# A change to a kernel

A Trainium2 kernel in raw Bass. Each change is traced through the code before it is run; then its result is given, and at the end why.

## The inputs

From the reference program:

~~~python
D_MODEL = 2048
BATCH = 1
SEQ = 512
DEPTH = 2
DEC_BATCH = 8
DEC_SEQ = 4
PAST_LEN = 2048
PAGE_SIZE = 128
WINDOW = 128
ATT_HEAD_DIM = 64
ATT_Q_HEADS = D_MODEL // ATT_HEAD_DIM
ATT_KV_HEADS = 8
ATT_GROUP = ATT_Q_HEADS // ATT_KV_HEADS
ATT_INNER = ATT_Q_HEADS * ATT_HEAD_DIM
ATT_KV_WIDTH = ATT_KV_HEADS * ATT_HEAD_DIM
ATT_BLOCK = WINDOW
ATT_IN_COLS = ATT_INNER + 2 * ATT_KV_WIDTH + ATT_INNER
M_HEADS = 8
M_DV = D_MODEL // M_HEADS
M_DK = M_DV // 2
M_QK_WIDTH = M_HEADS * M_DK
M_INNER = M_HEADS * M_DV
M_CHUNK = 64
M_IN_COLS = 2 * M_QK_WIDTH + 3 * M_INNER + 2 * M_HEADS
N_ATT_LAYERS = (DEPTH + 1) // 2
N_MLSTM_LAYERS = DEPTH // 2
NORM_EPS = 1e-6
kernel_name = "hybrid_swa_sink_mlstm_sandwich_adaln_step"
_drawn_inputs = setup_inputs
def setup_inputs(seed: int = 0) -> dict:
    key = jax.random.key(seed)
    ks = jax.random.split(key, 24)
    f32 = jnp.float32
    w_buf = min(WINDOW, PAST_LEN)
    nrm = lambda k, shape, s=1.0: (jax.random.normal(k, shape, f32) * s).astype(f32)
    b_if_i = nrm(ks[18], (N_MLSTM_LAYERS, M_HEADS), 0.1)
    b_if_f = jnp.broadcast_to(jnp.linspace(3.0, 6.0, M_HEADS, dtype=f32), (N_MLSTM_LAYERS, M_HEADS)) \
        + nrm(ks[19], (N_MLSTM_LAYERS, M_HEADS), 0.1)
    return {
        "x_prompt": nrm(ks[0], (BATCH, SEQ, D_MODEL)),
        "x_sample": nrm(ks[1], (DEC_BATCH, DEC_SEQ, D_MODEL)),
        "c_prompt": nrm(ks[2], (BATCH, D_MODEL)),
        "c_sample": nrm(ks[3], (DEC_BATCH, D_MODEL)),
        "cache_k": nrm(ks[4], (N_ATT_LAYERS, DEC_BATCH, w_buf, ATT_KV_HEADS, ATT_HEAD_DIM)),
        "cache_v": nrm(ks[5], (N_ATT_LAYERS, DEC_BATCH, w_buf, ATT_KV_HEADS, ATT_HEAD_DIM)),
        "state_C": nrm(ks[6], (N_MLSTM_LAYERS, DEC_BATCH, M_HEADS, M_DK, M_DV)),
        "state_n": nrm(ks[7], (N_MLSTM_LAYERS, DEC_BATCH, M_HEADS, M_DK)),
        "state_m": nrm(ks[8], (N_MLSTM_LAYERS, DEC_BATCH, M_HEADS)),
        "w_ada": nrm(ks[9], (DEPTH, D_MODEL, 3 * D_MODEL), 0.5 * D_MODEL ** -0.5),
        "b_ada": nrm(ks[10], (DEPTH, 3 * D_MODEL), 0.02),
        "g_pre": 1.0 + nrm(ks[11], (DEPTH, D_MODEL), 0.02),
        "g_post": 1.0 + nrm(ks[12], (DEPTH, D_MODEL), 0.02),
        "w_in_attn": nrm(ks[13], (N_ATT_LAYERS, D_MODEL, ATT_IN_COLS), D_MODEL ** -0.5),
        "sinks": nrm(ks[14], (N_ATT_LAYERS, ATT_Q_HEADS), 0.5),
        "w_out_attn": nrm(ks[15], (N_ATT_LAYERS, ATT_INNER, D_MODEL), ATT_INNER ** -0.5),
        "w_in_mlstm": nrm(ks[16], (N_MLSTM_LAYERS, D_MODEL, M_IN_COLS), D_MODEL ** -0.5),
        "b_if_mlstm": jnp.concatenate([b_if_i, b_if_f], axis=-1),
        "g_head_mlstm": 1.0 + nrm(ks[20], (N_MLSTM_LAYERS, M_HEADS, M_DV), 0.02),
        "w_out_mlstm": nrm(ks[17], (N_MLSTM_LAYERS, M_INNER, D_MODEL), M_INNER ** -0.5),
    }
def setup_inputs(seed=0):
    import zlib
    import numpy as np
    out = dict(_drawn_inputs(seed))
    spreads = {}
    factors = {'g_post': 5.008, 'g_head_mlstm': 8.0}
    for name, (base, spread) in spreads.items():
        noise = np.random.default_rng([zlib.crc32(name.encode()), seed]).standard_normal(out[name].shape)
        drawn = base * np.exp(spread * noise) if base else spread * noise
        out[name] = __import__('jax').numpy.asarray(drawn.astype(out[name].dtype))
    for name, factor in factors.items():
        out[name] = (out[name] * factor).astype(out[name].dtype)
    return out
~~~

## The kernel

This version passes the check below. Parts that the changes do not touch are left out, as marked.

~~~python
from contextlib import ExitStack
import numpy as np
import concourse.bass as bass
from concourse import mybir
F32 = mybir.dt.float32
F32R = mybir.dt.float32r
ALU = mybir.AluOpType
ACT = mybir.ActivationFunctionType
AX = mybir.AxisListType.X
ds = bass.ds
P = 128
D = 2048
KT = D // P
TP = 512
NB, ND = 8, 4
TS = NB * ND
T = TP + TS
# ... lines 18 to 20 left out
QH, KVH, HD = 32, 8, 64
GR = 4
MH, DK, DV = 8, 128, 256
# ... lines 24 to 43 left out
SQ_PARTS = {(5, 1): range(0, 4), (5, 3): range(4, 8), (6, 1): range(8, 12), (6, 3): range(12, KT)}
STRIPS = 4
RING = 4
PIECES = [(kg, t) for kg in range(4) for t in range(5)]
# ... lines 48 to 58 stand in the diff
    c[:, C_ONE:C_ONE + P] = 1.0
    slopes = (2.0 ** (-8.0 * np.arange(1, QH + 1) / QH)).astype(np.float32)
    c[:, C_SLP:C_SLP + QH] = slopes
    p = np.arange(P)
# ... lines 63 to 76 left out
    j = np.arange(NB * WIN)[None, :]
    dc = t + WIN - j % WIN
    c[:, C_NEGS:C_NEGS + 1024] = np.where((j // WIN == b) & (dc < WIN), -dc, BIG)
    j = np.arange(TS)[None, :]
    dn = t - j % ND
    c[:, C_NEGS + 1024:C_NEGS + 1056] = np.where((j // ND == b) & (dn >= 0), -dn, BIG)
    s, t = np.arange(P)[:, None], np.arange(P)[None, :]
# ... lines 84 to 90 stand in the diff
    out = {}
    for name, size in sizes:
        out[name] = (at, size)
        at += size
    assert at <= ARENA, at
    return out
UW = offsets([(f"strip{i}", SW) for i in range(RING)])
XW = offsets([("x", KT * T), ("sq", 2 * T), ("r", T), ("vec", P)])
# ... lines 99 to 108 stand in the diff
    n = base + c * per + k
    return n if r is None else r * per + n
def fixed(eng, value):
# ... lines 112 to 114 left out
        self.eng, self.sem, self.base, self.k, self.it, self.per = eng, sem, 0, 0, (None, 0), 0
# ... lines 116 to 120 left out
        self.base, self.k, self.it, self.per = self.base + self.k, 0, (reg, 0), per
    def leave(self, iters):
        assert self.k == self.per, f"a loop body has {self.k} steps, not {self.per}"
        self.base, self.k, self.it, self.per = self.base + iters * self.per, 0, (None, 0), 0
def trunk(nc, x_prompt, x_sample, c_prompt, c_sample, cache_k, cache_v, state_C, state_n, state_m,
# ... lines 126 to 128 left out
    with ExitStack() as ctx:
        def sb(name, shape, dt=F32):
            return ctx.enter_context(nc.sbuf_tensor(name, shape, dt))
        def sem(name):
            return ctx.enter_context(nc.semaphore(name))
# ... lines 134 to 143 left out
        fix = sb("fix", [P, C_FIX])
# ... lines 145 to 149 left out
        MX = ctx.enter_context(nc.psum_tensor("MX", [P, 4, 512], F32))
        def area(table, name):
            a, n = table[name]
            return arena[:, a:a + n]
        ident = fix[:, C_ID:C_ID + P]
        ones = fix[:, C_ONE:C_ONE + P]
# ... lines 156 to 166 left out
        vT, vtok = area(A0, "vT"), area(A0, "vtok")
# ... lines 168 to 175 left out
        PT = soft[:, 1024:1536]
        negd, negs = area(A0, "negd"), area(A0, "negs")
        q1, k1, v1 = area(A1, "q"), area(A1, "k"), area(A1, "v").rearrange("p (a t) -> p a t", a=2)
# ... lines 179 to 193 stand in the diff
        qa, qn, emt = area(A1, "qa"), area(A1, "qn"), area(A1, "emt")
        hh = area(A1, "h").rearrange("p (a t) -> p a t", a=2)
        aB = area(A1, "h")[:, 0:TP]
        cs = area(A1, "cs").rearrange("p (b e) -> p b e", b=NB)
        sB = area(A1, "sb").rearrange("p (j t) -> p j t", j=3)
# ... lines 199 to 204 stand in the diff
        LI = area(A1, "h")[GP, 0:T]
        LF = area(A1, "h")[GP, T:2 * T]
        Ub = area(A1, "qa")[GP, :]
        Wr = area(A1, "qn")[GP, :]
        Bc = area(A1, "emt")[GP, :]
        Mr = area(A1, "S")[GP, 0:T]
        tg = area(A1, "D")[GP, 0:16]
        m0s = area(A1, "D")[GP, 16:24]
# ... lines 213 to 261 left out
        gl_in, gate_done = sem("gl_in"), sem("gate_done")
        gate_d, gate_a = sem("gate_d"), sem("gate_a")
        gate_ps, gate_v, gate_cols = sem("gate_ps"), sem("gate_v"), sem("gate_cols")
        tr1_ready, vt_done, wk_done, rb_done = sem("tr1_ready"), sem("vt_done"), sem("wk_done"), sem("rb_done")
        sc1_ready, arg_done, ab_done, emt_done = (sem("sc1_ready"), sem("arg_done"), sem("ab_done"),
                                                  sem("emt_done"))
        Dexp_done, P_done = sem("Dexp_done"), sem("P_done")
        G_ready, sb_done, S_done = sem("G_ready"), sem("sb_done"), sem("S_done")
        dsarg_done, dsexp_done, Ps_done = sem("dsarg_done"), sem("dsexp_done"), sem("Ps_done")
# ... lines 271 to 276 stand in the diff
        cs_in, cs_out, Sp_out = sem("cs_in"), sem("cs_out"), sem("Sp_out")
        nT_ps, nT_done = sem("nT_ps"), sem("nT_done")
        fin_ready, fin_a = sem("fin_ready"), sem("fin_a")
# ... lines 280 to 332 left out
        def _(sp):
# ... lines 334 to 412 left out
            for n, (kg, t) in enumerate(PIECES):
                sp.wait_ge(fin_a, n + 1)
                rows_, cols = (P if t < 4 else TS), slice(512 * kg, 512 * kg + 512)
                dst = y_prompt[0, P * t:P * t + P, cols] if t < 4 else y_sample.rearrange("b t d -> (b t) d")[:, cols]
# ... lines 417 to 421 left out
        def _(pool):
# ... lines 423 to 428 left out
            for t in range(5):
# ... lines 430 to 438 left out
                if t == 1:
                    pool.dma_start(nsink[:, 0:QH], sinks.broadcast_to([P, QH])).then_inc(sink_in, 16)
                    for a in range(2):
                        for bl in range(2):
                            src = sinks.rearrange("o (m a l h) -> (o a l) m h", m=GR, a=2, l=2)[2 * a + bl]
                            p0 = 64 * a + 32 * bl
                            for h in range(2):
                                dst = nsink[p0:p0 + 32, QH + 4 * h:QH + 4 * h + 4]
# ... lines 447 to 455 left out
            pool.dma_start(area(A0, "negd"), const[:, C_NEGD:C_NEGD + 768]).then_inc(mask_in, 16)
            pool.dma_start(area(A0, "negs"), const[:, C_NEGS:C_NEGS + 1056]).then_inc(mask_in, 16)
# ... lines 458 to 462 left out
            def store_kv(it):
# ... lines 464 to 469 left out
                pool.dma_start(nv_p.rearrange(flat)[0][:, ds(m * P, P)], vtok[:, 384:512]).then_inc(kv_stored, 16)
# ... lines 471 to 475 left out
            pool.dma_start(nk_s[0, :, 0:WIN - ND], cache_k[0, :, ND:WIN]).then_inc(kv_stored, 16)
            pool.dma_start(nv_s[0, :, 0:WIN - ND], cache_v[0, :, ND:WIN]).then_inc(kv_stored, 16)
# ... lines 478 to 495 left out
            pool.wait_ge(x_ready, KT)
            pool.dma_start(x_spill, xflat).then_inc(spilled, 16)
            pool.wait_ge(spilled, 32)
# ... lines 499 to 505 stand in the diff
            C_in = state_C[0].rearrange("b h k e -> h k b e")
# ... lines 507 to 514 stand in the diff
                h = c if r is None else r + c
                pool.wait_ge(gate_done, 1)
                pool.wait_ge(S_done, val(0, 1, it, 1))
                pool.dma_start(nC_p.rearrange("o b h k e -> (o b h) k e")[ds(h, 1)].rearrange("o k e -> (o k) e"),
                               S[:, 3, :]).then_inc(Sp_out, 16)
                new, at = fixed(pool, val(0, NB, it, NB)), fixed(pool, h)
                pool.wait_ge(gate_done, 1)
                pool.wait_ge(cnew_done, new)
                pool.dma_start(C_out[ds(at, 1)].rearrange("o k b e -> (o k) b e"), cs).then_inc(cs_out, 16)
                if more:
                    pool.wait_ge(gate_done, 1)
                    pool.wait_ge(cs_out, val(0, 16, it, 16))
                    pool.dma_start(cs, C_in[ds(h + 1, 1)].rearrange("o k b e -> (o k) b e")).then_inc(cs_in, 16)
# ... lines 528 to 535 left out
            pool.wait_ge(cs_out, 16 * MH)
            pool.wait_ge(Sp_out, 16 + 16 * MH)
            pool.wait_ge(head_done, 1 + MH)
# ... lines 539 to 545 left out
        def _(pe):
            mm, tr = pe.matmul, pe.transpose
# ... lines 548 to 590 left out
            tr(MX[:, 2, 0:80], gvec, ident[0:80, 0:80]).then_inc(vec_ps, 1)
# ... lines 592 to 628 left out
            def kv_turn(m):
# ... lines 630 to 636 left out
                tr(MX[0:TS, 1, 2 * P:3 * P], kT[:, P + TP:P + T], ident).then_inc(tv_ready, 1)
# ... lines 638 to 656 left out
            def sample_turn(m, half):
# ... lines 658 to 660 left out
                tr(MX[0:TS, 2, 0:P], SPs[:, 1024:1056], ident).then_inc(ts_ready, 1)
# ... lines 662 to 758 left out
            def out_product(ph, h_base, n, extra={}):
# ... lines 760 to 777 left out
                for f in range(2):
                    last = mm(MX[:, f, 0:HT], ones, rB[:, HT * f:HT * f + HT], start=True, stop=True)
# ... lines 780 to 782 left out
            entry("gate", it0, 0, {}, 2 * KT)
            def gate_turn():
                pe.wait_ge(gate_d, 1)
# ... lines 786 to 792 stand in the diff
                if p == 0:
                    pe.wait_ge(gate_cols, 1)
                    pe.wait_ge(*freed_at("l1", m, L1K.rindex("V")))
                    pe.wait_ge(head_done, val(1, 1, m))
                    for bank, src in ((0, k1), (1, v1[:, 0, :]), (2, v1[:, 1, :])):
# ... lines 798 to 804 stand in the diff
                    pe.wait_ge(vt_done, val(0, 3, m, 3))
                    pe.wait_ge(rb_done, val(0, 1, m, 1))
                    for c in range(4):
# ... lines 808 to 814 stand in the diff
                    pe.wait_ge(arg_done, val(0, 1, m, 1))
# ... lines 816 to 828 stand in the diff
                    for blk in range(2):
                        for c in range(4):
                            o = MX[:, blk, P * c:P * c + P]
                            mm(o, vt1[:, c, P * blk:P * blk + P], Dm[:, P * c:P * c + P],
                               start=True, stop=(c == 0))
                            if c:
                                mm(o, S[:, c - 1, P * blk:P * blk + P], qa[:, P * c:P * c + P],
                                   start=False, stop=True)
                    mm(MX[:, 2, :], ones, Dm[:, :], start=True, stop=False)
                    mm(MX[:, 2, P:TP], ones, qn[:, P:TP], start=False, stop=True).then_inc(num_ready, 1)
# ... lines 839 to 859 stand in the diff
                    pe.wait_ge(hsq_done, val(0, 2, m, 2))
                    mm(MX[:, 0, 0:NB], ks, wbh, start=True, stop=True)
                    for f in range(2):
                        for blk in range(2):
                            last = mm(MX[:, 1 + f, 0:HT], ones, hsq[:, blk, HT * f:HT * f + HT],
                                      start=(blk == 0), stop=(blk == 1))
# ... lines 866 to 881 left out
            def normaliser_turn():
                pe.wait_ge(head_done, 1 + MH)
                tr(MX[0:72, 0, 0:P], nout, ident).then_inc(nT_ps, 1)
# ... lines 885 to 895 left out
        def _(act):
# ... lines 897 to 901 left out
            act.dma_start(fix[:, :], const[:, 0:C_FIX]).then_inc(const_in, 16)
# ... lines 903 to 910 left out
            fn(cT[:, 0:KT * NSEQ], MX[:, 3, 0:KT * NSEQ], ACT.Copy).then_inc(ct_ready, 1)
            def round_hi(ph, it, e, j=0):
# ... lines 913 to 916 left out
                if ph == "gate":
                    fn(w_hi[s][:, :].rearrange("p (k a n) -> p k a n", k=KT, n=32)[:, :, 0:2, 0:8],
                       raw[s][:, 0:KT * 16].rearrange("p (k a n) -> p k a n", k=KT, n=8),
                       ACT.Copy).then_inc(hi_done, 1)
                    return
                fn(w_hi[s][:, :], raw[s][:, :], ACT.Copy).then_inc(hi_done, 1)
            def mod_copy(n):
# ... lines 924 to 926 left out
                fn(misc[0:MROWS, 0:512], PJ[0:MROWS, 2 * pair_of("ada0", n), :], ACT.Copy).then_inc(mod_copied, 1)
# ... lines 928 to 938 left out
            def modulate(l, n):
                act.wait_ge(hs_done, l + 1)
                fn(h_hi[:, :, TP:T], obuf[:, :, TP:T], ACT.Copy).then_inc(hs_hi, 1)
# ... lines 942 to 949 left out
            def split_out(blocks):
                for k in blocks:
                    fn(h_hi[:, k, :], obuf[:, k, :], ACT.Copy).then_inc(hh_hi, 1)
            for e in range(8):
# ... lines 954 to 963 left out
                if e < 5:
# ... lines 965 to 967 left out
                    for b in range(2):
                        fn(xw[:, 4 * b:4 * b + 4, P * e:P * e + n],
                           MX[:, b, 0:4 * n].rearrange("p (k t) -> p k t", k=4), ACT.Copy).then_inc(xe_a, 1)
# ... lines 971 to 974 left out
            def attend(m, p):
                if p == 0:
                    act.wait_ge(tv_ready, val(0, 1, m, 1))
                    act.wait_ge(kv_stored, val(32, 64, m))
                    fn(vtok, MX[:, 0, :], ACT.Copy).then_inc(tv_done, 1)
                    fn(kout, MX[:, 1, 0:P], ACT.Copy).then_inc(tv_done, 1)
                    fn(vks[0:TS, 0:P], MX[0:TS, 1, P:2 * P], ACT.Copy).then_inc(tv_done, 1)
                    fn(vks[0:TS, P:2 * P], MX[0:TS, 1, 2 * P:3 * P], ACT.Copy).then_inc(tv_done, 1)
                if p in (2, 5):
                    half = p // 3
                    act.wait_ge(smax_ready, val(0, 2, m, half + 1))
                    fn(SPs, SPs, ACT.Exp, bias=st[:, 1:2], accum_out=st[:, 2:3]).then_inc(sexp_ready, 1)
                    fn(st[:, 4:5], st[:, 3:4], ACT.Exp).then_inc(sexp_ready, 1)
                if p in (4, 8):
                    half = p // 8
                    act.wait_ge(ts_ready, val(0, 2, m, half + 1))
                    fn(PTs, MX[:, 0:2, :].rearrange("p a t -> p (a t)"), ACT.Copy).then_inc(pts_done, 1)
                    fn(PTn, MX[0:TS, 2, 0:P], ACT.Copy).then_inc(pts_done, 1)
                if 0 <= p - 12 < 16:
                    x = p - 12
                    act.wait_ge(tr_ready, val(0, 16, m, x + 1))
                    fn(PT, MX[:, 2, :], ACT.Copy).then_inc(pt_done, 1)
                if 0 <= p - 10 < 16:
# ... lines 998 to 1004 left out
                    fn(st[:, o + 8:o + 10], st[:, o + 4:o + 6], ACT.Exp).then_inc(pexp_ready, 1)
            def empty0(it, m, e, nq, nz):
# ... lines 1007 to 1022 left out
                if kind == "K":
# ... lines 1024 to 1027 left out
                    fn(two(kS[64:128, P:]), pj(pair, slice(0, 64)), ACT.Copy).then_inc(freed["a"], 1)
                if kind == "V":
                    fn(two(vT), pj(pair), ACT.Copy).then_inc(freed["a"], 1)
# ... lines 1031 to 1058 left out
            def out_product(ph, clear=()):
                def empty(k, used, blk):
# ... lines 1061 to 1065 left out
                    fn(obuf[:, ds(blk, 1), :].rearrange("p o (a t) -> p (o a) t", a=2), pj(pair),
                       ACT.Copy).then_inc(freed["a"], 1)
                def ahead(k, r):
# ... lines 1069 to 1071 left out
                    fn(w_hi[s][:, :], raw[s][:, :], ACT.Copy).then_inc(hi_done, 1)
                for seg in SEGS[ph]:
                    for r, i, k in blocks_of(act, ph, seg):
# ... lines 1075 to 1078 left out
                        else:
# ... lines 1080 to 1083 left out
                            fn(misc[0:MROWS, 0:512], MX[0:MROWS, 2, :], ACT.Copy).then_inc(mod_copied, 1)
# ... lines 1085 to 1099 left out
            fn(two(LI), pj(pair_of("gate", 0), slice(0, 8)), ACT.Copy).then_inc(gate_a, 1)
            fn(two(LF), pj(pair_of("gate", 0), slice(32, 40)), ACT.Copy).then_inc(freed["a"], 1)
            def gates():
                act.wait_ge(gate_v, 1)
                chain(fn(Bc, Bc, ACT.Exp, scale=-1.0))
# ... lines 1105 to 1111 stand in the diff
                h = c if r is None else r + c
                if p == 0:
                    act.wait_ge(tr1_ready, val(0, 1, m, 1))
# ... lines 1115 to 1121 stand in the diff
                    fn(emt[:, 0:TP], MX[:, 3, :], ACT.Exp, scale=-1.0).then_inc(emt_done, 1)
                    act.wait_ge(arg_done, val(0, 1, m, 1))
                    for ch in range(4):
                        dc = Dm[:, P * ch:P * ch + P]
                        fn(dc, dc, ACT.Exp, bias=Uc[:, ds(h + 8 * ch, 1)]).then_inc(Dexp_done, 1)
                if p == 2:
                    act.wait_ge(G_ready, val(0, 1, m, 1))
                    fn(sB, MX[:, 3, P:P + 3 * TS].rearrange("p (j t) -> p j t", j=3), ACT.Copy).then_inc(sb_done, 1)
                    act.wait_ge(dsarg_done, val(0, 1, m, 1))
                    fn(Ds[0:TS, :], Ds[0:TS, :], ACT.Exp, bias=Uc[0:TS, ds(h + 32, 1)]).then_inc(dsexp_done, 1)
                    fn(emt[:, TP:T], sB[:, 2, :], ACT.Exp, scale=-1.0).then_inc(emt_done, 1)
                if p == 4:
# ... lines 1134 to 1139 stand in the diff
                    for blk in range(2):
                        fn(hsq[:, blk, :], hh[:, blk, :], ACT.Square).then_inc(hsq_done, 1)
                if p == 8:
                    act.wait_ge(ms1_done, val(0, 1, m, 1))
                    fn(qa, qa, ACT.Sqrt).then_inc(rt1_done, 1)
            def empty1(it, m, e, seen):
# ... lines 1146 to 1154 left out
                if kind in "QKV":
# ... lines 1156 to 1160 left out
                    dst = {"Q": q1, "K": k1, "V": v1[:, seen, :]}[kind]
# ... lines 1162 to 1183 left out
            act.wait_ge(head_done, MH)
# ... lines 1185 to 1187 left out
            act.wait_ge(head_done, 1 + MH)
# ... lines 1189 to 1199 left out
        def _(dve):
            chain = Chain(dve, dch)
            tt, ts, stt, cp = dve.tensor_tensor, dve.tensor_scalar, dve.scalar_tensor_tensor, dve.tensor_copy
# ... lines 1203 to 1210 left out
            ts(c_rows, c_rows, 0.5, None, ALU.mult).then_inc(ct_rows, 1)
            dve.wait_ge(vec_ps, 1)
            cp(gT[:, :], MX[:, 2, 0:80]).then_inc(g_ready, 1)
            dve.wait_ge(g_ready, 1)
            chain(ts(gT[:, 64:80], gT[:, 64:80], 0.25, None, ALU.mult))
            def split_lo(ph, it, e, j=0):
                s = slot_of(ph, e, j)
                dve.wait_ge(hi_done, unit_no(ph, it, e, j) + 1)
                if ph == "gate":
                    view = "p (k a n) -> p k a n"
                    tt(w_lo[s][:, :].rearrange(view, k=KT, n=32)[:, :, 0:2, 0:8],
                       raw[s][:, 0:KT * 16].rearrange(view, k=KT, n=8),
                       w_hi[s][:, :].bitcast(F32).rearrange(view, k=KT, n=32)[:, :, 0:2, 0:8],
                       ALU.subtract).then_inc(lo_done, 1)
# ... lines 1225 to 1231 left out
            def mean_square(n):
# ... lines 1233 to 1236 left out
                ts(two(rB), MX[:, 0:2, 0:HT], 1.0 / D, EPS, ALU.mult, ALU.add).then_inc(ms_ready, 1)
# ... lines 1238 to 1240 left out
            def gain(l):
                A = modT[:, 48 * l + 16:48 * l + 32, :]
                gp = gT[:, KT * l:KT * l + KT].unsqueeze(2).broadcast_to([P, KT, NSEQ])
                stt(A, A, 1.0, gp, ALU.add, ALU.mult).then_inc(A_ready, 1)
# ... lines 1245 to 1249 left out
            def norm_split(l, n):
# ... lines 1251 to 1259 left out
                tt(x4, x4, per_seq(modT[:, 48 * l:48 * l + 16, 1:NSEQ]), ALU.add).then_inc(hs_done, 1)
# ... lines 1261 to 1274 left out
                tt(h_lo[:, :, TP:T], xs, h_hi[:, :, TP:T].bitcast(F32), ALU.subtract).then_inc(hs_ready, 1)
# ... lines 1276 to 1364 left out
            def attend(m, p):
                if p == 0:
                    dve.wait_ge(ck_ready, val(0, 1, m, 1))
                    for j in range(2):
# ... lines 1369 to 1371 left out
                        cp(ckS[64:128, cols], MX[0:64, 2 + j, :]).then_inc(ck_done, 1)
# ... lines 1373 to 1387 left out
            def empty_z(ph, it, e, blk, nth):
                dve.wait_ge(th_done, nth)
                ob = obuf[:, ds(blk, 1), :].rearrange("p o (a t) -> p (o a) t", a=2)
                stt(ob, ob, 1.0, pj(pair_of(ph, e)), ALU.add, ALU.mult).then_inc(freed["d"], 1)
# ... lines 1392 to 1421 left out
            def out_product(ph, clear=()):
                base = KT if ph == "out0" else 3 * KT
                def ahead(k, r):
                    s = slot_of(ph, k + 1)
                    dve.wait_ge(hi_done, r * 2 + (UNIT0[ph] + k + 2))
                    tt(w_lo[s][:, :], raw[s][:, :], w_hi[s][:, :].bitcast(F32), ALU.subtract).then_inc(lo_done, 1)
                def add(k, r):
# ... lines 1429 to 1431 left out
                    tt(rB, rB, sqb[:, k % 2, :], ALU.add).then_inc(sq_used, 1)
# ... lines 1433 to 1454 left out
            def residual(l, n):
# ... lines 1456 to 1469 left out
                def added(k):
                    dve.wait_ge(y_scaled, k + (KT * l + 1))
                    xk = xw[:, ds(k, 1), 0:TP].rearrange("p o t -> p (o t)")
                    tt(xk, xk, obuf[:, ds(k, 1), 0:TP].rearrange("p o t -> p (o t)"), ALU.add).then_inc(x_ready, 1)
# ... lines 1474 to 1486 left out
            def gates():
                dve.wait_ge(gate_a, 1)
                dve.wait_ge(freed["a"], FREED0["a"]["gate"] + 1)
                dve.wait_ge(gl_in, 96)
# ... lines 1491 to 1493 left out
                tt(Bc, Bc, LF, ALU.max).then_inc(gate_v, 1)
                dve.wait_ge(gate_a, 2)
# ... lines 1496 to 1498 left out
                for ch in range(4):
                    cc = slice(P * ch, P * ch + P)
                    chain(dve.tensor_tensor_scan(Bc[:, cc], orow, LF[:, cc], 0.0, ALU.mult, ALU.add))
                B4 = Bc[:, TP:T].rearrange("p (b t) -> p b t", t=ND)
                F4 = LF[:, TP:T].rearrange("p (b t) -> p b t", t=ND)
                chain(cp(B4[:, :, 0], F4[:, :, 0]))
                for t in range(1, ND):
                    chain(tt(B4[:, :, t], B4[:, :, t - 1], F4[:, :, t], ALU.add))
                chain(tt(Ub, LI, Bc, ALU.subtract))
# ... lines 1508 to 1559 stand in the diff
                       cm.unsqueeze(1).broadcast_to([P, 4, P]), ALU.add).then_inc(arg_done, 1)
                    dve.wait_ge(ab_done, val(0, 1, m, 1))
                    chain(tt(qa[:, 0:TP], q1[:, 0:TP], aB, ALU.mult))
                    dve.wait_ge(Dexp_done, val(0, 4, m, 4))
                    tt(Dm, Dm, MX[:, 0, :], ALU.mult).then_inc(P_done, 1)
                if p == 2:
                    dve.wait_ge(G_ready, val(0, 1, m, 1))
                    dve.wait_ge(sb_done, val(0, 1, m, 1))
                    dve.wait_ge(Sp_out, val(16, 16, m))
# ... lines 1569 to 1576 left out
                    cp(nout[:, ds(h + 64, 1)], nn[:, 3:4]).then_inc(S_done, 1)
                    tt(Ds[0:TS, :], sB[0:TS, 0, :], sm[0:TS, :], ALU.add).then_inc(dsarg_done, 1)
                    chain(tt(qa[:, TP:T], q1[:, TP:T], sB[:, 1, :], ALU.mult))
                    chain(tt(qn[:, TP:T].rearrange("p (b t) -> p b t", t=ND), qa[:, TP:T].rearrange("p (b t) -> p b t", t=ND),
                             nsT[:, :, ds(h, 1)].broadcast_to([P, NB, ND]), ALU.mult))
                    dve.wait_ge(dsexp_done, val(0, 1, m, 1))
                    tt(Ds[0:TS, :], Ds[0:TS, :], MX[0:TS, 3, 64:64 + TS], ALU.mult).then_inc(Ps_done, 1)
                if p == 4:
                    dve.wait_ge(abs_done, val(0, 1, m, 1))
# ... lines 1586 to 1593 stand in the diff
                    chain(dve.reciprocal(qs_, qs_))
                    tt(hh[:, :, TP:T], MX[:, 3, 0:64].rearrange("p (a t) -> p a t", a=2),
                       qs_.unsqueeze(1).broadcast_to([P, 2, TS]), ALU.mult).then_inc(hout_done, 1)
                if p == 7:
# ... lines 1598 to 1604 stand in the diff
                    no = nout[:, 0:64].rearrange("p (b h) -> p b h", b=NB)[:, :, ds(h, 1)].rearrange("p b o -> p (b o)")
                    al = sB[:, 1, :].rearrange("p (b t) -> p b t", t=ND)[:, :, 3]
                    ns = nsT[:, :, ds(h, 1)].rearrange("p b o -> p (b o)")
                    chain(tt(no, ns, al, ALU.mult))
                    chain(tt(no, no, MX[:, 0, 0:NB], ALU.add))
# ... lines 1610 to 1618 left out
            def empty1(it, e, seen):
# ... lines 1620 to 1625 left out
                if kind == "O":
# ... lines 1627 to 1629 left out
                    stt(ob, misc[:, :], 1.0, ob, ALU.add, ALU.mult).then_inc(freed["d"], 1)
            def layer1(it, prev):
                seen = dict.fromkeys("ZOQKV", 0)
                for e in range(len(L1K) + 1):
# ... lines 1634 to 1643 left out
                        gate_maxima()
                    for at, i in ((e - 1, 1), (e, 0)):
                        if 0 <= at < len(L1K):
# ... lines 1647 to 1653 stand in the diff
                layer1((r, 1), (r, 0))
            chain.leave(MH - 1)
            split_out(3, range(7))
            memory((None, MH - 1), 8)
            dve.wait_ge(head_done, 1 + MH)
            split_out(3, range(7, KT))
            dve.wait_ge(nT_ps, 1)
            cp(area(A1, "wk")[0:72, 0:P], MX[0:72, 0, 0:P]).then_inc(nT_done, 1)
# ... lines 1662 to 1684 left out
~~~

## The check

Each version is built for the chip and then run in the instruction-level simulator with its race detector on. The run must end, and the outputs must be finite and agree with the reference within bounds. A version can fail by a data race, a semaphore race, a deadlock, NaN or inf, wrong values, a read of memory that it has not written, or a refusal by the build. The simulator fills memory that was never written with NaN and refuses most reads of bytes that still belong to an earlier tile.

## Change 1, to the kernel above

~~~diff
--- before.py
+++ after.py
@@ -48,11 +48,12 @@
 SW = 4 * 512
 MROWS = 105
 C_ID, C_ONE, C_SLP, C_SLS, C_SEL = 0, 128, 256, 288, 296
-C_FIX = 305
-C_NEGD, C_NEGS = 305, 305 + 768
+C_OH, C_SS = 305, 313
+C_FIX = C_SS + 2 * TS
+C_NEGD, C_NEGS = C_FIX, C_FIX + 768
 C_L0 = C_NEGS + 1056
 C_CM, C_SM, C_BM = C_L0, C_L0 + 128, C_L0 + 160
-C_ALL = C_L0 + 168
+C_ALL = C_L0 + 170
 def constants():
     c = np.zeros((P, C_ALL), np.float32)
     c[:, C_ID:C_ID + P] = np.eye(P)
@@ -84,7 +85,16 @@
     c[:, C_CM:C_CM + P] = np.where(s <= t, 0.0, BIG)
     s, t = np.arange(TS)[:, None], np.arange(TS)[None, :]
     c[0:TS, C_SM:C_SM + TS] = np.where((s // ND == t // ND) & (s <= t), 0.0, BIG)
-    c[0:TS, C_BM:C_BM + NB] = (np.arange(TS)[:, None] // ND == np.arange(NB)[None, :])
+    for j in range(4):
+        for s in range(TS):
+            b = s // ND
+            if b % 4 == j:
+                c[32 * j + s, C_BM + b] = 1.0
+                c[32 * j + s, C_BM + NB + b // 4] = 1.0
+                c[32 * j + s, C_SS + TS * (b // 4) + s] = 1.0
+    for j in range(3):
+        for h in range(MH):
+            c[32 * j + h, C_OH + h] = 1.0
     return c
 ARENA = 12520
 def offsets(sizes, at=0):
@@ -99,10 +109,10 @@
 A0 = offsets([("q", 4 * TP), ("qs", P), ("kT", P + T), ("kS", P + T), ("vT", T), ("vtok", TP),
               ("vks", 256), ("kout", P), ("ckraw", 1024), ("cv", 1024), ("ckT", 1024), ("ckS", 1024),
               ("soft", 1536), ("negd", 768), ("negs", 1056)])
-A1 = offsets([("q", T), ("k", T), ("v", 2 * T), ("vtok", 4 * DV), ("wk", 4 * P), ("rows", 3 * T),
+A1 = offsets([("q", T), ("k", T), ("v", 2 * T), ("vtok", 4 * DV), ("wk", 4 * P), ("R", T), ("RB", T), ("ksv", 3 * P), ("wks", 2 * P), ("wbh", 8), ("wbq", 16),
               ("S", 4 * DV), ("n", 8), ("D", TP), ("qa", T), ("qn", T), ("emt", T), ("h", 2 * T),
               ("cs", NB * DV), ("sb", 3 * TS), ("Ds", TS), ("Uc", 40), ("wc", 40), ("wb", 64),
-              ("nsT", 64), ("nout", 72), ("cm", 128), ("sm", 32), ("bm", 8)])
+              ("nsT", 64), ("nout", 72), ("cm", 128), ("sm", 32), ("bm", 10)])
 SLOW = dict(allow_slow_non_contiguous=True)
 def val(base, per, it, k=0):
     r, c = it
@@ -179,15 +189,13 @@
         hsq = v1
         vt1 = area(A1, "vtok").rearrange("p (c e) -> p c e", c=4)
         wk = area(A1, "wk").rearrange("p (c e) -> p c e", c=4)
-        rows = area(A1, "rows")
-        wks = rows[0:TS, 0:1024].rearrange("p (b e) -> p b e", b=NB)
-        ksv = rows[0:TS, 1024:1408]
+        wks = area(A1, "wks").rearrange("p (c e) -> p c e", c=2)
+        ksv, wbh = area(A1, "ksv"), area(A1, "wbh")
         ks, vs = ksv[:, 0:P], ksv[:, P:3 * P]
-        wbh = rows[0:TS, 1408:1416]
         GP = slice(64, 64 + MH)
-        BP = slice(96, 96 + MH)
-        R = rows[GP, :].rearrange("p (j t) -> p j t", j=3)
-        RB = rows[BP, :].rearrange("p (j t) -> p j t", j=3)
+        Rt, RBt = area(A1, "R"), area(A1, "RB")
+        R = [Rt[32 * j:32 * j + MH, :] for j in range(3)]
+        RB = [RBt[32 * j:32 * j + MH, :] for j in range(3)]
         S = area(A1, "S").rearrange("p (c e) -> p c e", c=4)
         nn = area(A1, "n")
         Dm = area(A1, "D")
@@ -199,6 +207,7 @@
         Ds = area(A1, "Ds")
         Uc, wc = area(A1, "Uc"), area(A1, "wc")
         wb = area(A1, "wb").rearrange("p (h b) -> p h b", h=MH)
+        wbq = area(A1, "wbq").rearrange("p (h c) -> p h c", h=MH)
         nsT = area(A1, "nsT").rearrange("p (b h) -> p b h", b=NB)
         nout = area(A1, "nout")
         cm, sm, bm = area(A1, "cm"), area(A1, "sm"), area(A1, "bm")
@@ -271,6 +280,7 @@
         num_ready, nums_ready, abs_done, abss_done = (sem("num_ready"), sem("nums_ready"),
                                                       sem("abs_done"), sem("abss_done"))
         hout_done, hsq_done = sem("hout_done"), sem("hsq_done")
+        hp_done, qc_ready, qg_done = sem("hp_done"), sem("qc_ready"), sem("qg_done")
         cu_ready, cnew_done, ss1_ready = sem("cu_ready"), sem("cnew_done"), sem("ss1_ready")
         ms1_done, rt1_done, head_done = sem("ms1_done"), sem("rt1_done"), sem("head_done")
         th_done = sem("th_done")
@@ -499,7 +509,7 @@
             pool.wait_ge(h_ready, 3 * KT)
             pool.dma_start(cm, const[:, C_CM:C_CM + 128]).then_inc(gl_in, 16)
             pool.dma_start(sm, const[:, C_SM:C_SM + 32]).then_inc(gl_in, 16)
-            pool.dma_start(bm, const[:, C_BM:C_BM + 8]).then_inc(gl_in, 16)
+            pool.dma_start(bm, const[:, C_BM:C_BM + 10]).then_inc(gl_in, 16)
             pool.dma_start(m0s, state_m[0].rearrange("b h -> h b"), **SLOW).then_inc(gl_in, 16)
             pool.dma_start(bif, b_if_mlstm.rearrange("o (g h) -> h (o g)", g=2), **SLOW).then_inc(gl_in, 16)
             pool.dma_start(nrow, state_n[0].rearrange("b h d -> (b h) d")).then_inc(gl_in, 16)
@@ -507,8 +517,8 @@
             C_out = nC_s[0].rearrange("b h k e -> h k b e")
             pool.dma_start(cs, C_in[0]).then_inc(cs_in, 16)
             pool.wait_ge(gate_done, 1)
-            pool.dma_start(nm_p.rearrange("o b h -> h (o b)"), R[:, 2, TP - 1:TP], **SLOW).then_inc(Sp_out, 16)
-            pool.dma_start(nm_s[0].rearrange("b h -> h b"), R[:, 2, TP:T].rearrange("p (b t) -> p b t", t=ND)[:, :, 3], **SLOW)\
+            pool.dma_start(nm_p.rearrange("o b h -> h (o b)"), R[2][:, TP - 1:TP], **SLOW).then_inc(Sp_out, 16)
+            pool.dma_start(nm_s[0].rearrange("b h -> h b"), R[2][:, TP:T].rearrange("p (b t) -> p b t", t=ND)[:, :, 3], **SLOW)\
                 .then_inc(out_done, 16)
             def states(it, more):
                 r, c = it
@@ -786,7 +796,10 @@
                 for c in range(5):
                     n = P if c < 4 else TS
                     tr(MX[0:n, 0, 8 * c:8 * c + 8], Ub[:, P * c:P * c + n], ident[GP, 64:72])
-                    tr(MX[0:n, 1, 8 * c:8 * c + 8], Wr[:, P * c:P * c + n], ident[GP, 64:72])
+                    if c < 4:
+                        tr(MX[:, 1, 8 * c:8 * c + 8], Wr[:, P * c:P * c + n], ident[GP, 64:72])
+                for j in range(4):
+                    mm(MX[32 * j:32 * j + 32, 1, 32:40], Wr[:, TP:T], ident[GP, 64:72], start=True, stop=True)
                 pe.wait_ge(gl_in, 96)
                 tr(MX[:, 2, 0:64], nrow, ident[0:64, 0:64]).then_inc(gate_ps, 1)
             def memory(m, p):
@@ -798,7 +811,9 @@
                         for c in range(4):
                             tr(MX[:, bank, P * c:P * c + P], src[:, P * c:P * c + P], ident)
                     for j, src in enumerate((k1, v1[:, 0, :], v1[:, 1, :])):
-                        last = tr(MX[0:TS, 3, P * j:P * j + P], src[:, TP:T], ident)
+                        for i in range(4):
+                            last = mm(MX[32 * i:32 * i + 32, 3, P * j:P * j + P], src[:, TP:T], ident,
+                                      start=True, stop=True)
                     last.then_inc(tr1_ready, 1)
                 if p == 1:
                     pe.wait_ge(wk_done, val(0, 6, m, 6))
@@ -808,7 +823,7 @@
                         mm(MX[:, 0, P * c:P * c + P], k1[:, P * c:P * c + P], q1[:, P * c:P * c + P],
                            start=True, stop=True)
                     for j in range(3):
-                        last = mm(MX[:, 1 + j, :], fix[BP, C_ONE:C_ONE + P], RB[:, j, 0:TP],
+                        last = mm(MX[:, 1 + j, :], fix[32 * j:32 * j + MH, C_ONE:C_ONE + P], RB[j][:, 0:TP],
                                   start=True, stop=True)
                     last.then_inc(sc1_ready, 1)
                 if p == 2:
@@ -816,13 +831,14 @@
                     pe.wait_ge(ab_done, val(0, 1, m, 1))
                     pe.wait_ge(emt_done, val(0, 2, m, 1))
                     for c in range(4):
+                        if c < 3:
+                            mm(MX[:, 3, P + TS * c:P + TS * c + TS], fix[32 * c:32 * c + MH, C_ONE:C_ONE + P],
+                               RB[c][:, TP:T], start=True, stop=True)
                         mm(MX[:, 1 + c // 2, DV * (c % 2):DV * (c % 2) + DV], wk[:, c, :], vt1[:, c, :],
                            start=True, stop=True)
                     for c in range(4):
                         mm(MX[:, 3, c:c + 1], wk[:, c, :], ones[:, 0:1], start=True, stop=True)
-                    mm(MX[0:TS, 3, 64:64 + TS], k1[:, TP:T], q1[:, TP:T], start=True, stop=True)
-                    mm(MX[:, 3, P:P + 3 * TS], fix[BP, C_ONE:C_ONE + P], RB[:, :, TP:T],
-                       start=True, stop=True).then_inc(G_ready, 1)
+                    mm(MX[0:TS, 3, 64:64 + TS], k1[:, TP:T], q1[:, TP:T], start=True, stop=True).then_inc(G_ready, 1)
                 if p == 4:
                     pe.wait_ge(P_done, val(0, 1, m, 1))
                     pe.wait_ge(S_done, val(0, 1, m, 1))
@@ -839,21 +855,29 @@
                 if p == 5:
                     pe.wait_ge(Ps_done, val(0, 1, m, 1))
                     pe.wait_ge(cs_in, val(0, 16, m, 16))
+                    pe.wait_ge(abs_done, val(0, 1, m, 1))
+                    for b in range(NB):
+                        j, c = b % 4, b // 4
+                        last = mm(MX[32 * j:32 * j + 32, 2, DV * c:DV * c + DV], qa[:, TP:T], cs[:, b, :],
+                                  start=True, stop=True)
+                    last.then_inc(qc_ready, 1)
+                if p == 6:
+                    pe.wait_ge(qg_done, val(0, 1, m, 1))
                     for blk in range(2):
-                        mm(MX[:, 3, TS * blk:TS * blk + TS], vs[:, P * blk:P * blk + P], Ds[0:TS, :],
-                           start=True, stop=False)
-                        for b in range(NB):
-                            mm(MX[:, 3, TS * blk + ND * b:TS * blk + ND * b + ND],
-                               cs[:, b, P * blk:P * blk + P], qa[:, TP + ND * b:TP + ND * b + ND],
-                               start=False, stop=(b == NB - 1))
+                        o = MX[:, 3, TS * blk:TS * blk + TS]
+                        mm(o, vs[0:TS, P * blk:P * blk + P], Ds[0:TS, :], start=True, stop=False)
+                        for c in range(2):
+                            mm(o, Dm[:, DV * c + P * blk:DV * c + P * blk + P], fix[:, C_SS + TS * c:C_SS + TS * c + TS],
+                               start=False, stop=(c == 1))
                     mm(MX[:, 3, 64:64 + TS], ones[0:TS, :], Ds[0:TS, :], start=True, stop=False)
                     mm(MX[:, 3, 64:64 + TS], ones, qn[:, TP:T], start=False, stop=True)\
                         .then_inc(nums_ready, 1)
                 if p == 7:
                     pe.wait_ge(hout_done, val(0, 1, m, 1))
                     for b in range(NB):
-                        last = mm(MX[:, b // 2, DV * (b % 2):DV * (b % 2) + DV], wks[:, b, :], vs,
-                                  start=True, stop=True)
+                        j, c = b % 4, b // 4
+                        rows = slice(32 * j, 32 * j + TS)
+                        last = mm(MX[:, j, DV * c:DV * c + DV], wks[rows, c, :], vs[rows, :], start=True, stop=True)
                     last.then_inc(cu_ready, 1)
                 if p == 8:
                     pe.wait_ge(cnew_done, val(0, NB, m, NB))
@@ -1105,7 +1129,7 @@
                 fn(Bc, Bc, ACT.Ln, bias=1.0).then_inc(gate_a, 1)
             def gate_exps():
                 act.wait_ge(gate_v, 2)
-                fn(R[:, 1, :], R[:, 1, :], ACT.Exp).then_inc(gate_a, 1)
+                fn(R[1], R[1], ACT.Exp).then_inc(gate_a, 1)
                 fn(Wr, Wr, ACT.Exp).then_inc(gate_a, 1)
             def memory(m, p):
                 r, c = m
@@ -1115,7 +1139,7 @@
                     for j in range(2):
                         fn(vt1[:, :, P * j:P * j + P], MX[:, 1 + j, :].rearrange("p (c e) -> p c e", c=4),
                            ACT.Copy).then_inc(vt_done, 1)
-                    fn(ksv, MX[0:TS, 3, 0:3 * P], ACT.Copy).then_inc(vt_done, 1)
+                    fn(ksv, MX[:, 3, 0:3 * P], ACT.Copy).then_inc(vt_done, 1)
                 if p == 1:
                     act.wait_ge(sc1_ready, val(0, 1, m, 1))
                     fn(aB, MX[:, 2, :], ACT.Copy).then_inc(ab_done, 1)
@@ -1134,6 +1158,10 @@
                     act.wait_ge(num_ready, val(0, 1, m, 1))
                     fn(Dm, MX[:, 2, :], ACT.Abs).then_inc(abs_done, 1)
                 if p == 5:
+                    act.wait_ge(qc_ready, val(0, 1, m, 1))
+                    act.wait_ge(hp_done, val(0, 1, m, 1))
+                    fn(Dm, MX[:, 2, :], ACT.Copy).then_inc(qg_done, 1)
+                if p == 6:
                     act.wait_ge(nums_ready, val(0, 1, m, 1))
                     fn(qn[:, TP:T], MX[:, 3, 64:64 + TS], ACT.Abs).then_inc(abss_done, 1)
                     act.wait_ge(hout_done, val(0, 1, m, 1))
@@ -1508,52 +1536,55 @@
             def gate_maxima():
                 orow = fix[GP, C_ONE:C_ONE + P]
                 U4 = Ub[:, TP:T].rearrange("p (b t) -> p b t", t=ND)
+                chain(dve.memset(Rt[0:GP.stop, :], 0.0))
                 chain(dve.memset(tg[:, 0:1], 0.0))
                 for ch in range(4):
                     cc = slice(P * ch, P * ch + P)
                     chain(dve.tensor_tensor_scan(Mr[:, cc], orow, Ub[:, cc], tg[:, ch:ch + 1], ALU.mult, ALU.max))
                     end = P * ch + P - 1
                     chain(tt(tg[:, ch + 1:ch + 2], Bc[:, end:end + 1], Mr[:, end:end + 1], ALU.add))
-                    chain(ts(R[:, 1, cc], Mr[:, cc], tg[:, ch:ch + 1], -1.0, ALU.subtract, ALU.mult))
+                    chain(ts(R[1][:, cc], Mr[:, cc], tg[:, ch:ch + 1], -1.0, ALU.subtract, ALU.mult))
                     chain(ts(Wr[:, cc], Ub[:, cc], Mr[:, end:end + 1], None, ALU.subtract))
                 M4 = Mr[:, TP:T].rearrange("p (b t) -> p b t", t=ND)
                 U4 = Ub[:, TP:T].rearrange("p (b t) -> p b t", t=ND)
                 chain(tt(M4[:, :, 0], m0s, U4[:, :, 0], ALU.max))
                 for t in range(1, ND):
                     chain(tt(M4[:, :, t], M4[:, :, t - 1], U4[:, :, t], ALU.max))
-                chain(tt(R[:, 1, TP:T].rearrange("p (b t) -> p b t", t=ND), m0s.unsqueeze(2).broadcast_to([MH, NB, ND]),
+                chain(tt(R[1][:, TP:T].rearrange("p (b t) -> p b t", t=ND), m0s.unsqueeze(2).broadcast_to([MH, NB, ND]),
                          M4, ALU.subtract))
                 chain(tt(Wr[:, TP:T].rearrange("p (b t) -> p b t", t=ND), U4,
                          M4[:, :, 3:4].broadcast_to([MH, NB, ND]), ALU.subtract))
-                chain(ts(R[:, 0, :], Mr, -1.0, None, ALU.mult))
-                tt(R[:, 2, :], Bc, Mr, ALU.add).then_inc(gate_v, 1)
+                chain(ts(R[0], Mr, -1.0, None, ALU.mult))
+                tt(R[2], Bc, Mr, ALU.add).then_inc(gate_v, 1)
                 dve.wait_ge(gate_v, 2)
                 dve.wait_ge(gate_a, 4)
                 dve.drain().then_inc(gate_d, 1)
                 dve.drain().then_inc(gate_done, 1)
             def gate_columns():
                 dve.wait_ge(gate_ps, 1)
-                for src, dst in ((0, Uc), (1, wc)):
-                    chain(cp(dst[:, 0:32], MX[:, src, 0:32]))
-                    chain(cp(dst[0:TS, 32:40], MX[0:TS, src, 32:40]))
+                chain(cp(Uc[:, 0:32], MX[:, 0, 0:32]))
+                chain(cp(Uc[0:TS, 32:40], MX[0:TS, 0, 32:40]))
+                chain(cp(wc, MX[:, 1, 0:40]))
                 chain(cp(nsT.rearrange("p b h -> p (b h)"), MX[:, 2, 0:64]))
-                chain(tt(wb[0:TS], wc[0:TS, 32:40].unsqueeze(2).broadcast_to([TS, MH, NB]),
-                         bm[0:TS, :].unsqueeze(1).broadcast_to([TS, MH, NB]), ALU.mult))
+                chain(tt(wb, wc[:, 32:40].unsqueeze(2).broadcast_to([P, MH, NB]),
+                         bm[:, 0:NB].unsqueeze(1).broadcast_to([P, MH, NB]), ALU.mult))
+                chain(tt(wbq, wc[:, 32:40].unsqueeze(2).broadcast_to([P, MH, 2]),
+                         bm[:, NB:NB + 2].unsqueeze(1).broadcast_to([P, MH, 2]), ALU.mult))
                 dve.drain().then_inc(gate_cols, 1)
             def memory(m, p):
                 r, c = m
                 h = c if r is None else r + c
                 if p == 0:
-                    ts(rows[BP, :], rows[GP, :], fix[GP, ds(h + (C_ID + 64), 1)], None, ALU.mult).then_inc(rb_done, 1)
+                    ts(RBt[0:GP.stop, :], Rt[0:GP.stop, :], fix[0:GP.stop, ds(h + C_OH, 1)], None, ALU.mult).then_inc(rb_done, 1)
                     dve.wait_ge(tr1_ready, val(0, 1, m, 1))
                     for ch in range(4):
                         ts(wk[:, ch, :], MX[:, 0, P * ch:P * ch + P], wc[:, ds(h + 8 * ch, 1)], None, ALU.mult)\
                             .then_inc(wk_done, 1)
                     dve.wait_ge(vt_done, val(0, 3, m, 3))
-                    tt(wks, MX[0:TS, 3, 0:P].unsqueeze(1).broadcast_to([TS, NB, P]),
-                       wb[0:TS, ds(h, 1), :].rearrange("p o b -> p (o b)").unsqueeze(2).broadcast_to([TS, NB, P]),
+                    tt(wks, MX[:, 3, 0:P].unsqueeze(1).broadcast_to([P, 2, P]),
+                       wbq[:, ds(h, 1), :].rearrange("p o c -> p (o c)").unsqueeze(2).broadcast_to([P, 2, P]),
                        ALU.mult).then_inc(wk_done, 1)
-                    cp(wbh, wb[0:TS, ds(h, 1), :].rearrange("p o b -> p (o b)")).then_inc(wk_done, 1)
+                    cp(wbh, wb[:, ds(h, 1), :].rearrange("p o b -> p (o b)")).then_inc(wk_done, 1)
                 if p == 1:
                     dve.wait_ge(sc1_ready, val(0, 1, m, 1))
                     tt(Dm.rearrange("p (c t) -> p c t", c=4), MX[:, 1, :].rearrange("p (c t) -> p c t", c=4),
@@ -1586,8 +1617,9 @@
                     dve.wait_ge(emt_done, val(0, 2, m, 2))
                     chain(tt(Dm, Dm, emt[:, 0:TP], ALU.max))
                     chain(dve.reciprocal(Dm, Dm))
-                    chain(tt(hh[:, :, 0:TP], MX[:, 0:2, :], Dm.unsqueeze(1).broadcast_to([P, 2, TP]), ALU.mult))
-                if p == 5:
+                    tt(hh[:, :, 0:TP], MX[:, 0:2, :], Dm.unsqueeze(1).broadcast_to([P, 2, TP]), ALU.mult)\
+                        .then_inc(hp_done, 1)
+                if p == 6:
                     dve.wait_ge(abss_done, val(0, 1, m, 1))
                     qs_ = qn[:, TP:T]
                     chain(tt(qs_, qs_, emt[:, TP:T], ALU.max))
@@ -1598,7 +1630,7 @@
                     dve.wait_ge(cu_ready, val(0, 1, m, 1))
                     for b in range(NB):
                         stt(cs[:, b, :], cs[:, b, :], sB[:, 1, ND * b + 3:ND * b + 4],
-                            MX[:, b // 2, DV * (b % 2):DV * (b % 2) + DV], ALU.mult, ALU.add).then_inc(cnew_done, 1)
+                            MX[:, b % 4, DV * (b // 4):DV * (b // 4) + DV], ALU.mult, ALU.add).then_inc(cnew_done, 1)
                 if p == 8:
                     dve.wait_ge(ss1_ready, val(0, 1, m, 1))
                     ts(two(qa), MX[:, 1:3, 0:HT], 1.0 / DV, EPS, ALU.mult, ALU.add).then_inc(ms1_done, 1)
@@ -1647,7 +1679,7 @@
                             age, p = memory_points(at, i)
                             if (it, prev)[age] is not None:
                                 memory((it, prev)[age], p)
-            LOOP_M = 1 + (2 + 9 + 2) + 3 + 2 + (2 + 2 + 1)
+            LOOP_M = 1 + (2 + 9 + 2) + 2 + 2 + (2 + 2 + 1)
             layer1((None, 0), None)
             with dve.Fori(0, MH - 1) as r:
                 chain.enter(r, LOOP_M)
~~~

### Trace

1. Hunks in diff order.
 - Constants: `C_OH`=305, `C_SS`=313, `C_FIX`=377; `C_ALL` ends at `C_L0`+170; `C_BM` takes 10 columns on 128 partitions; one-hot and selector tables are filled.
 - `A1`: `rows` becomes `R, RB, ksv, wks, wbh, wbq`; `bm` is 10. The views change; R[j] sits at partitions 32j..32j+7.
 - Semaphores `hp_done, qc_ready, qg_done` are added.
 - Pool: `bm` DMA width; R[2] stores.
 - PE: `gate_turn` quadrant matmuls, p0 replicas, p1 and p2 RB products, p5 split into p5 and p6, p7 banks.
 - ACT: R[1] exp, full `ksv`, p5 copy into `Dm`, old p5 moved to p6.
 - DVE: memset of `Rt`, gate columns, p0, p4 `hp_done`, p5 to p6, p7 bank index, `LOOP_M`.

2. Space. Running sums in A1: q,k,v 2176; vtok 3200; wk 3712; R 4256; RB 4800; ksv 5184; wks 5440; wbh 5448; wbq 5464; S 6488; n 6496; D 7008; qa, qn, emt 8640; h 9728; cs 11776; sb 11872; Ds 11904; Uc, wc 11984; wb 12048; nsT 12112; nout 12184; cm 12312; sm 12344; bm 12354. In bytes 49416 against 12520*4 = 50080, so the assert holds. `fix` grows 72 words.

3. Constants. `C_SS` top index is 313+32+31=376, inside 377. `bm` reads `C_BM`..`C_BM+10`, exactly to `C_ALL`. `act.dma_start(fix[:, :], const[:, 0:C_FIX])` loads the new tables. Closed.

4. Gate rows. Are all bytes of `Rt[0:72]` written before the p0 product reads them? `memset(Rt[0:GP.stop, :], 0.0)` is chained first, then R[1] (from 32), R[0], R[2] (from 64) are filled across columns 0..543. The R[2] write raises `gate_v`, which DVE awaits, and `gate_a` 4 covers the ACT exp of R[1]. Inputs `Mr, tg, Bc, m0s` all start at 64, so no two SBUF inputs lie in different quadrants; only the output starts elsewhere. Could the memset hit old arena data on partitions outside 64..71? DVE passed `gl_in` 96, whose DMAs follow the pool's `spilled` and `h_ready` waits, as printed. Closed.

5. Gate columns. `mm(MX[32j:32j+32, 1, 32:40], Wr[:, TP:T], ident[GP, 64:72])` gives Wr^T [32,8] in each quadrant; operands both start at 64 and K is 8. Transposes fill columns 0:32. Thus `cp(wc, MX[:, 1, 0:40])` reads only written words. `wb` and `wbq` use bm after gl_in 96.

6. p0. `ts(RBt[0:72], Rt[0:72], fix[0:72, ds(h + C_OH, 1)])` keeps row 32j+h for each j; inputs start at 0. Can it overwrite RB while PE still reads the previous head? The last RB readers are in p2, before the matmul carrying `G_ready`; the Trainium skill's TensorE page says matmuls complete in program order, and DVE waited on `G_ready` in p2. Closed. The replicas `mm(MX[32*i:...], src[:, TP:T], ident)` have M=32 and fill partitions 0..127, columns 0..383 of bank 3; ACT's `ksv` copy reads exactly that. The wks product reads bank 3 only after `vt_done` 3, so ACT and DVE do not meet there.

7. Row tiles. The PSUM page warns that different row tiles must not write one bank together. In p1 row tiles 0, 32, 64 go to banks 1, 2, 3. In p2 all three go to bank 3: does that collide? Order is RB0, wk c=0, RB1, wk c=1, RB2, wk c=2; each wk matmul has K=128 and occupies every row tile, so consecutive small products are separated by a full-array matmul on in-order PE. In p7, b=0..3 use row tile j and bank j, b=4..7 repeat the same pairing at columns 256..511. No row tile shares a bank with another. ACT's earlier bank-3 read is covered by `emt_done`, bank 1 by `arg_done`, bank 2 by `ab_done`.

8. p5 arithmetic. For b=6: j=2, c=1, output partitions 64..95, columns 256..511 of bank 2, holding q·C_6 for all 32 tokens. Selector row 32*2+s, s=24..27, has a one at `C_SS+32+s`. For b=0 it is row s=0..3 at `C_SS+s`; for b=7 row 96+28..31. Sum over c gives each token its own sequence. Is bank 2 free? PE waits `abs_done`, ACT's only printed p4 reader. A second start in a quadrant clears bits only, and no accumulation there is open.

9. `Dm` reuse. ACT overwrites `Dm` in p5; DVE's p4 readers end with the hh product that raises `hp_done`, awaited by ACT. PE reads it in p6 after `qg_done`. The next head's DVE write comes after p6, where DVE waited `abss_done`, itself behind `nums_ready`. Closed.

10. Lost chain on the hh product. Do readers of `hh[:, :, 0:TP]`, or writers of banks 0 and 1, still have order? ACT squares hh after its own `hp_done` wait. PE's p7 writes follow `qg_done`, which follows `hp_done`. DVE's later use in p8 follows `ss1_ready`, behind `hsq_done`, behind ACT. `LOOP_M` falls by one, matching p4's three chains becoming two; the p6 pair still counts two.

11. State update. wks[32j+s, c] is nonzero only for b=j+4c; `rows = slice(32j, 32j+TS)`, so b=5 uses j=1, c=1, bank 1, columns 256..511, and DVE reads `MX[:, b % 4, DV * (b // 4)...]`, the same place. In p8 `ks` and `wbh` now have K=128; bm's b%4==j condition counts each token once. PE overwrites banks 2 and 3 after `qg_done` and `hout_done`.

12. Deadlock. PE p5 needs ACT p4; ACT p5 needs PE p5 and DVE p4; PE p6 needs ACT p5; ACT p6 raises `abss_done` before waiting `hout_done` from DVE p6; PE p7 follows. No cycle. The scheduling of p=6 is in `memory_points`, left out. The wait protecting `hsq` (aliasing v1) against the next V copies is also left out, so the later squaring cannot be fully checked there.

13. The riskiest new access is ACT's copy over `Dm`, closed by `act.wait_ge(hp_done, val(0, 1, m, 1))`; next is the bank-3 trio in p2, closed by the interleaved full matmuls. No printed line yields a fault, so a pass is forecast, with the omitted schedule as the residue.

Verdict before the run: it passes the check (chance of passing: 80 in 100).

### Result

The version failed with a data race.

~~~text
PsumBankConflict: PSUM bank conflict (core 0): PE WRITE(MX) and the earlier PE WRITE(MX) both use PSUM bank 7, partitions 0-31, and nothing orders them: the earlier instruction is PE instruction #7541 and engine PE is only synchronized with PE instructions through #7492. PSUM collision: two Tensor Engine matmuls from different row tiles (stationary operands at SBUF partitions 0 and 32, tiling mode 32x128) write the same PSUM bank quadrant (partitions 0-127 and 0-127) without ordering. The PE array runs different row tiles of one tiling mode concurrently; on trn2 this is NRT error 1004 (PSUM_COLLISION) at 4 or more fp32 columns per matmul and silently wrong sums at 1-2 columns.
Prior Instruction I-6042 :  PE Matmult wait:S[emt_done]>=1 out=[dt.float32@MX_set+1664:[[2048, 128], [1, 32]]] in=[dt.float32@arena_set+4768:[[12520, 8], [1, 32]], dt.float32@fix_set+128:[[377, 8], [1, 128]]] start_tensor_calc=True stop_tensor_calc=True tile_size=(32, 128) tile_position=(0, 0) 
Current Instruction I-6044 :  PE Matmult out=[dt.float32@MX_set+1696:[[2048, 128], [1, 32]]] in=[dt.float32@arena_set+405408:[[12520, 8], [1, 32]], dt.float32@fix_set+12192:[[377, 8], [1, 128]]] start_tensor_calc=True stop_tensor_calc=True tile_size=(32, 128) tile_position=(32, 0) 
~~~

## Trying a fix

The message names two PE writes to PSUM bank 7. Prior I-6042 writes `MX_set+1664`, which is 3*512 + 128, from row tile 0. Current I-6044 writes `MX_set+1696` from row tile 32, with its stationary operand at `fix_set+12192` = 32*377 + 128. They are the `RB[0]` and `RB[1]` products of p2, both in bank 3 of `MX`. Change 1 replaced one product from `BP` with three from row tiles 0, 32 and 64. The race detector does not count the `wk` matmul between them as order: its message says that nothing orders the pair; `RB[2]` has the same slip. A repair can order each product before the next. Banks 1 and 2 take the state products, so PE waits on a semaphore raised by the previous product. The p1 and p7 products pair each row tile with its own bank.

~~~diff
--- before.py
+++ after.py
@@ -282,4 +282,5 @@
         hout_done, hsq_done = sem("hout_done"), sem("hsq_done")
         hp_done, qc_ready, qg_done = sem("hp_done"), sem("qc_ready"), sem("qg_done")
+        rt_done = sem("rt_done")
         cu_ready, cnew_done, ss1_ready = sem("cu_ready"), sem("cnew_done"), sem("ss1_ready")
         ms1_done, rt1_done, head_done = sem("ms1_done"), sem("rt1_done"), sem("head_done")
@@ -832,7 +833,9 @@
                     pe.wait_ge(emt_done, val(0, 2, m, 1))
                     for c in range(4):
+                        if c in (1, 2):
+                            pe.wait_ge(rt_done, val(0, 3, m, c))
                         if c < 3:
                             mm(MX[:, 3, P + TS * c:P + TS * c + TS], fix[32 * c:32 * c + MH, C_ONE:C_ONE + P],
-                               RB[c][:, TP:T], start=True, stop=True)
+                               RB[c][:, TP:T], start=True, stop=True).then_inc(rt_done, 1)
                         mm(MX[:, 1 + c // 2, DV * (c % 2):DV * (c % 2) + DV], wk[:, c, :], vt1[:, c, :],
                            start=True, stop=True)
~~~

Each head raises `rt_done` three times, and PE waits for 3h+1 and 3h+2 before its second and third products, so each earlier write to bank 3 has completed. The third increment is counted by the next head's first wait. Only PE increments and waits, after the producing matmul was issued, so no cycle arises. The later phases p5 to p8 had not run in the first head; a fault hidden there, or the semaphore total, is the remaining risk. Chance of passing: 80 in 100.

The patched version passed the check.

The run bears out that the p2 trio was the reported fault, and no second fault shows with it cured; the patched version was not run on a chip. The two waits supply the completion order that the race detector asks for between the row tiles, so the patch cures the reported fault. Holding the three rows' sample columns in one quadrant, as before the change, would leave a single row tile; that takes back part of the change and was not run with the rest of it.

## Why change 1 failed

The rule comes from the message and the Trainium skill's PSUM page: different row tiles must not access one PSUM bank at the same time, and software must order them. Before the change a single product from `BP` wrote all these columns, so there was no second row tile.

Whether the K=128 matmul between two products keeps them apart on a chip is not settled: not run.

The trace in hindsight. Step 7 went wrong. It found the exact trio, then closed it with "each wk matmul has K=128 and occupies every row tile, so consecutive small products are separated by a full-array matmul on in-order PE". That turned issue order, with a wide matmul in between, into the synchronization that the PSUM page asks of software. The race detector did not count the wide matmul as that: its message says that nothing orders the two writes. The patched version keeps the wide matmuls where they were, adds the waits, and passes.

The printed code showed it: three row tiles, one bank, and no `wait_ge` between the issues. Step 13 repeats the closing line and wrongly ranks `Dm` first; its "No printed line yields a fault" is false for the same reason.

The recounted numbers hold: the arena sum of 12354 words, the `C_SS` top index 376, and the one-step fall of `LOOP_M`.

To carry over. When matmuls run on different row tiles, list the PSUM bank each one writes. When they are of one tiling mode, either give each row tile its own bank or quadrant, or use a single row tile, or make the later write wait until the earlier one has completed, by a semaphore wait of PE on that matmul or through another engine, or by an explicit drain of PE; for the race detector, do not count an unrelated full-array matmul in the queue as that order.
